# A change to a kernel

A Trainium2 kernel in raw Bass. Each change is traced through the code before it is run; then its result is given, and at the end why.

## The inputs

From the reference program:

~~~python
D_MODEL = 1024
BATCH = 1
SEQ = 512
DEPTH = 1
N_HEADS = 8
HEAD_DIM = 64
N_KV_GROUPS = 2
HEADS_PER_GROUP = N_HEADS // N_KV_GROUPS
ATTN_WIDTH = N_HEADS * HEAD_DIM
KV_WIDTH = N_KV_GROUPS * HEAD_DIM
CMP_BLOCK = 32
CMP_STRIDE = 16
CMP_HIDDEN = 128
SEL_BLOCK = 64
SEL_TOP = 16
WINDOW = 512
Q_CHUNK = 64
FORCE_BONUS = 1.0e4
NEG_INF = -1.0e30
CONV_CH = 512
CONV_WIDTH = 31
FFN_DIM = 2816
FFN_CONV_WIDTH = 3
NORM_EPS = 1e-6
IN_SIZES = (ATTN_WIDTH, KV_WIDTH, KV_WIDTH, KV_WIDTH, KV_WIDTH, KV_WIDTH, KV_WIDTH,
            3 * N_HEADS, 2 * CONV_CH, 2 * D_MODEL)
N_IN = sum(IN_SIZES)
DEPTH_2 = 2
GRID_W = 64
Q_BLOCK = 128
EPS = 1e-6
ROPE_THETA = 10000.0
A_HEADS = 8
A_KV_HEADS = 2
A_GROUPS = A_HEADS // A_KV_HEADS
A_Q = A_HEADS * HEAD_DIM
A_KV = A_KV_HEADS * HEAD_DIM
A_OUT = A_Q
B_HEADS = 8
B_NOPE = 64
B_ROPE = 32
B_V = 64
B_Q_LORA = 256
B_KV_LORA = 128
B_OUT = B_HEADS * B_V
C_HEADS = 16
C_KV_HEADS = 4
C_GROUPS = C_HEADS // C_KV_HEADS
WINDOW_2 = 128
def setup_inputs(seed=0):
    out = dict(first_inputs(seed))
    for name, value in second_inputs(seed + 1).items():
        if name != "x":
            out[name + "_2"] = value
    return out
def setup_inputs(seed=0):
    import zlib
    import numpy as np
    out = dict(_drawn_inputs(seed))
    spreads = {}
    factors = {'cmp_pe_k': 8.0,
     'cmp_pe_v': 2.926,
     'conv_dw_b': 3.756,
     'conv_ln_g': 2.813,
     'conv_ln_b': 7.92,
     'ffn_dw_b': 4.115,
     'norm_w_2': 8.0,
     'ada_b_2': 4.52,
     'a_q_norm_2': 8.0,
     'a_k_norm_2': 8.0,
     'b_q_lora_norm_2': 8.0,
     'b_kv_lora_norm_2': 8.0,
     'b_w_uq_2': 3.18,
     'b_w_uk_2': 3.374,
     'c_sink_2': 8.0,
     'final_norm_2': 2.842}
    for name, (base, spread) in spreads.items():
        noise = np.random.default_rng([zlib.crc32(name.encode()), seed]).standard_normal(out[name].shape)
        drawn = base * np.exp(spread * noise) if base else spread * noise
        out[name] = __import__('jax').numpy.asarray(drawn.astype(out[name].dtype))
    for name, factor in factors.items():
        out[name] = (out[name] * factor).astype(out[name].dtype)
    return out
~~~

## The kernel

This version passes the check below. Parts that the changes do not touch are left out, as marked.

~~~python
from contextlib import ExitStack
import numpy as np
import concourse.bass as bass
from concourse import mybir
F32 = mybir.dt.float32
F32R = mybir.dt.float32r
I32 = mybir.dt.int32
ACT = mybir.ActivationFunctionType
ALU = mybir.AluOpType
AX_X = mybir.AxisListType.X
P = 128
T = 512
TT = T // P
D = 1024
DC = D // P
# ... lines 16 to 25 left out
FFN = 2816
FC = FFN // P
# ... lines 28 to 31 left out
UNITS = (
# ... lines 33 to 50 left out
UNIT = {u: n for n, u in enumerate(UNITS)}
NU = len(UNITS)
WS = 5
# ... lines 54 to 68 left out
AB_FILL = [("ega", 3), ("egb", 0), ("egb", 1), ("egb", 2), ("egb", 3)]
# ... lines 70 to 75 left out
    a = p // 4 * 8 + p % 4
    return a, a + 4
def c_slope(h):
# ... lines 79 to 84 stand in the diff
def fa_first(i):
    return (i - 20) // 2 if 20 <= i < 36 and i % 2 == 0 else None
def ada_late(i):
# ... lines 88 to 92 left out
    def up(self, key, by=1):
        self.n += by
        self.found[(self.name, key)] = self.n
        return self.sem, by
    def at(self, key):
        return self.sem, self.known.get((self.name, key), 1)
class Banks:
    def __init__(self, tiles, signals, known, found):
        self.tiles, self.signals, self.known, self.found = tiles, signals, known, found
        self.last, self.turn = {}, {}
    def take(self, pe, pool, key):
        n = self.turn.get(pool, 0)
        self.turn[pool] = n + 1
        b = pool[n % len(pool)]
        if b in self.last:
            name, step = self.known.get(("freed", self.last[b]), ("sq_ready", "x"))
            pe.wait_ge(*self.signals[name].at(step))
        self.last[b] = key
        self.found[("bank", key)] = b
        return self.tiles[b]
    def of(self, key):
        return self.tiles[self.known.get(("bank", key), 0)]
    def freed(self, key, signal, step):
        self.found[("freed", key)] = (signal.name, step)
LIN, SC, TR, OB = (0, 1), (2, 3), (4, 5), (6, 7)
WIDE = LIN + SC
H_BANKS = (6, 7)
UP, CACT = (0, 1, 2, 3, 6, 7), (4, 5)
N_FILL, N_S, N_O = (0,), (1, 2), (3, 6)
EOUT_BANKS = (0, 1, 2)
AB_FILL_BANK, AB_S, AB_O = (0,), (1, 2), (3, 6)
C_FILL, C_S, C_T, C_O, C_R = (0, 3), (1, 2), (4, 5), (6,), (7,)
def program(nc, d, out, known):
    found = {}
    ctx = ExitStack()
    with ctx:
        def sb(name, cols, dt=F32):
            return ctx.enter_context(nc.sbuf_tensor(name, [P] + list(cols), dt))
# ... lines 131 to 134 left out
        bank = Banks([ctx.enter_context(nc.psum_tensor(f"bank{b}", [P, 512], F32)) for b in range(8)],
                     signals, known, found)
# ... lines 137 to 140 left out
        with nc.sbuf_tensor("first", [P, 16 * T], F32) as first_use:
            pass
        ysplit = sb("ysplit", [16, T], F32R)
        z = first_use[:, 8 * T:8 * T + CC * ZW].rearrange("p (c t) -> p c t", c=CC)
        ctap = first_use[:, 8 * T + CC * ZW:8 * T + CC * ZW + CC * TAPS].rearrange("p (c n) -> p c n", c=CC)
        def yhi(k):
            return ysplit[:, k // 4 * 8 + k % 4, :]
        def ylo(k):
            return ysplit[:, k // 4 * 8 + 4 + k % 4, :]
        whi = sb("whi", [WS, D], F32R)
        with nc.sbuf_tensor("raw", [P, WS, D], F32) as raw:
            pass
        wlo = sb("wlo", [WS, D], F32R)
        ident, ones = sb("ident", [P]), sb("ones", [2])
        cols = sb("cols", [NCOLS])
        stat = sb("stat", [24, 16])
        nmax, rsum, rinv = sb("nmax", [192]), sb("rsum", [192]), sb("rinv", [192])
        XB, AB = DC * T, 18048
        xbuf = sb("xbuf", [XB])
        with nc.sbuf_tensor("arena", [P, AB], F32) as arena:
# ... lines 161 to 167 stand in the diff
        xT = xbuf[:].rearrange("p (c t) -> p c t", c=DC)
        place = [0]
        def area(n, at=None):
            if at is not None:
                place[0] = at
            a = place[0]
            place[0] += n
            assert place[0] <= AB, place[0]
            return arena[:, a:a + n]
        def col(name, i=0, n=1):
            return cols[:, COLS[name][0] + i:COLS[name][0] + i + n]
# ... lines 179 to 188 left out
        tail = place[0]
# ... lines 190 to 195 left out
        hs = sb("hs", [2, T])
# ... lines 197 to 219 left out
        modc, modp = sb("modc", [2, 3 * DC]), sb("modp", [2, 3 * DC])
        sq_sum = {"n2": arena[:, tail + T:tail + 2 * T], "f": ua[:, 0, :], "e": ua[:, 1, :]}
        statf = stat[:].rearrange("p a b -> p (a b)")
        EY, EV = 256, 296
        def st40(at):
            return statf[:, at:at + 40]
        ecq = chunks(arena[:, 10 * T:12 * T], 2)
        area(NR, 0)
# ... lines 228 to 233 stand in the diff
        abt = area(4 * T).rearrange("p (s h n) -> p s h n", s=2, h=2)
        zero = area(T)
        eq = chunks(arena[:, ab_at:ab_at + 4 * T], 4)
# ... lines 237 to 239 left out
        late = first_use[:, 8 * T:16 * T]
        cosA, sinA = late[:, 0:T], late[:, T:2 * T]
        uq = late[:, 2 * T:2 * T + 1536].rearrange("p (k h m) -> p k h m", k=2, h=8)
        uk, uv = late[:, 2 * T + 1536:3 * T + 1536], late[:, 3 * T + 1536:4 * T + 1536]
        cosT = late[:, 7 * T:8 * T]
        vB = chunks(h_use[:, 0:4 * T], 4)
# ... lines 246 to 251 stand in the diff
        otmp = chunks(area(2 * T), 2)
        osgr = area(T)
        p3 = area(3 * 2 * 3 * P).rearrange("p (s h n) -> p s h n", s=3, h=2)
# ... lines 255 to 263 left out
        gn, fgn = sb("gn", [2, DC]), sb("fgn", [DC])
# ... lines 265 to 268 left out
        unit_done = signal("unit_done")
        pe_did = signal("pe_did")
# ... lines 271 to 274 left out
        act_did = signal("act_did")
# ... lines 276 to 278 left out
        dve_did = signal("dve_did")
# ... lines 280 to 289 left out
        tabload = signal("tabload")
# ... lines 291 to 310 left out
        def _(pe):
            mm = nc.tensor.matmul
            def h_parts(k):
# ... lines 314 to 320 stand in the diff
                def piece(k):
                    if k == 0:
                        pe.wait_ge(w_split.sem, u + 1)
                        state["b"] = bank.take(pe, pool, (name, i))
                    if first:
                        pe.wait_ge(*first(k))
                    b = state["b"]
                    hi, lo = src(k)
                    for part, (w, x) in enumerate(((whi, hi), (whi, lo), (wlo, hi))):
# ... lines 330 to 340 stand in the diff
                for tt in range(TT):
                    m = nc.tensor.transpose(b[:, tt * P:(tt + 1) * P], src[:, tt * P:(tt + 1) * P], ident[:, :])
                m.then_inc(*pe_did.up((name, i, "T")))
            def sums(name, c, n, src=None, ready=None, pool=TR):
                pe.wait_ge(*(ready(c) if ready else sq_ready.at((name, c))))
                if c == 0:
                    bank.take(pe, pool, (name, "sum"))
                b = bank.tiles[found[("bank", (name, "sum"))]]
                x = src[:, c, :] if src is not None else sqt[:, known.get(("sqslot", (name, c)), 0), :]
                for tt in range(TT):
                    m = mm(b[:, tt:tt + 1], x[:, tt * P:(tt + 1) * P], ones[:, 0:1],
                           start=(c == 0 and tt == 0), stop=(c == n - 1), skip_group_check=True)
                m.then_inc(*pe_did.up((name, "sum", c)))
# ... lines 354 to 366 left out
            def sums_once(name, pool=TR):
                b = bank.take(pe, pool, (name, "sum"))
                sums_of(name, b).then_inc(*pe_did.up((name, "sum")))
            def spread(name, c0, pool=TR, at=0):
                pe.wait_ge(*dve_did.at((name, "stat")))
                b = bank.take(pe, pool, (name, "spread"))
                for tt in range(TT):
                    m = mm(b[:, tt * P:(tt + 1) * P], stat[:, c0, at + tt:at + tt + 1].to_broadcast([P, P]),
                           ident[:, :], start=True, stop=True)
                m.then_inc(*pe_did.up((name, "spread")))
            def norm(name, c0=0):
                stats(name, DC)
                spread(name, c0)
# ... lines 380 to 402 left out
            def n_values(s):
# ... lines 404 to 407 left out
                b = bank.tiles[found[("bank", ("O", "N", s // TT))]]
                for kt in range(qt + 1):
                    for half in range(2):
                        m = mm(b[64 * half:64 * half + 64, qt * P:(qt + 1) * P],
                               vtok[:, kt, br * P + half * HD:br * P + half * HD + HD],
                               npt[:, s % 2, half, kt * P:(kt + 1) * P], start=(kt == 0), stop=(kt == qt),
                               skip_group_check=True)
# ... lines 415 to 483 left out
            for i in range(n + 4):
# ... lines 485 to 492 left out
                if i % TT == 0:
                    part = unit(*(("ga", i // TT) if i < n else ("gb", 0)), inline=False, pool=N_FILL)
# ... lines 495 to 516 left out
            for i in range(DC):
# ... lines 518 to 529 left out
                m.then_inc(*unit_done.up(u))
            for i in range(DC):
                unit("wout", i, first=(lambda k: dve_did.at(("m", k))) if i == 0 else None)
            for i in range(2 * FC):
                part = unit("up", i, src=y_parts, first=(lambda k: dve_did.at(("n2lo", k))) if i == 0 else None,
                            inline=False, pool=UP)
# ... lines 536 to 541 left out
            def down_block(i, n):
                b = bank.tiles[n]
                u = UNIT[("down", i)]
                hi, lo = h_parts(i % DC)
# ... lines 546 to 551 left out
            for i in range(FC):
# ... lines 553 to 555 left out
                for n in (2, 3, 6, 7, 4, 5, 1, 0) if i < LATE else ():
                    if i == 0:
                        bank.take(pe, (n,), ("down", n))
                    m = down_block(i, n)
# ... lines 560 to 566 stand in the diff
            for n in range(DC):
                for i in range(LATE, FC):
                    m = down_block(i, n)
                    if n == DC - 1:
# ... lines 571 to 579 stand in the diff
                    bank.take(pe, TR, ("qk", "sum"))
                b = bank.tiles[found[("bank", ("qk", "sum"))]]
                for tt in range(TT):
                    m = mm(b[:, tt * 10 + 2 * c:tt * 10 + 2 * c + 2],
# ... lines 584 to 598 stand in the diff
            head_sums(4)
            spread("ckv", 11)
            unit("ega", 0)
            pe.wait_ge(*dve_did.at(("qk", "stat")))
            b = bank.take(pe, TR, ("qk", "spread"))
# ... lines 604 to 608 left out
            m.then_inc(*pe_did.up(("qk", "spread")))
# ... lines 610 to 636 left out
            def ab_values(s):
# ... lines 638 to 641 left out
                b = bank.tiles[found[("bank", ("O", "AB", p))]]
                for kt in range(TT):
                    for half in range(2):
                        v = ev[:, kt, half * HD:half * HD + HD] if p < 4 \
                            else vB[:, kt, (2 * p - 8 + half) * HD:(2 * p - 7 + half) * HD]
                        m = mm(b[64 * half:64 * half + 64, qt * P:(qt + 1) * P], v,
                               abt[:, s % 2, half, kt * P:(kt + 1) * P], start=(kt == 0), stop=(kt == TT - 1),
                               skip_group_check=True)
# ... lines 650 to 659 left out
            def values_b(tt):
                if tt == 0:
                    pe.wait_ge(*dve_did.at("ckv"))
# ... lines 663 to 680 left out
            for i in range(n + 4):
# ... lines 682 to 695 left out
                if i < 2 * len(AB_FILL):
                    if i % 2 == 0:
                        part = unit(*AB_FILL[i // 2], inline=False, pool=AB_FILL_BANK)
                    for k in range(4):
                        part(i % 2 * 4 + k)
                for j, k0, k1 in EOUT_FIRST.get(i, ()):
                    if k0 == 0:
                        eout[j] = unit("eout", j, src=e_parts, first=lambda k: dve_did.at(("ey", k)), inline=False,
                                       pool=EOUT_BANKS)
                    for k in range(k0, k1):
                        eout[j](k)
            for j in range(len(eout)):
# ... lines 708 to 717 stand in the diff
                unit("ov", i)
            turn_unit("ov", 0, otmp[:, 0, :])
            unit("og", 0)
# ... lines 721 to 740 left out
            def c_values(i):
# ... lines 742 to 749 left out
                for kt in (qt - 1,) if qt < TT - 1 else (qt - 1, qt):
                    q0 = max(kt - 1, 0)
                    nq = min(kt + 1, TT - 1) - q0 + 1
                    for half in range(2):
                        g = p // 4 * 2 + half
                        m = mm(b[64 * half:64 * half + 64, q0 * P:(q0 + nq) * P], ov[:, kt, g * HD:(g + 1) * HD],
                               pt_c(p, half, kt, q0 - kt + 1, nq), start=(kt == 0), stop=(kt == TT - 1),
                               skip_group_check=True)
# ... lines 758 to 771 left out
            for i in range(n + 4):
                if i < n:
                    c_scores(i)
                if i < n - TT:
                    part = unit("og", i // TT + 1, inline=False, pool=C_FILL) if i % TT == 0 else part
# ... lines 777 to 816 left out
        def _(sp):
            for c in range(DC):
                sp.dma_start(xT[:, c, :], d["xT"][c]).then_inc(*xload[c].up(0, 16))
            sp.dma_start(cols[:, :], d["cols"]).then_inc(*loaded.up("cols", 16))
            def load(turn, s, wait):
                if wait:
                    sp.wait_ge(unit_done.sem, turn * WS + (s + 1 - WS))
                u = turn * WS + s
                src = d["w"][bass.ds(u, 1)] if wait else d["w"][u:u + 1]
                sp.dma_start(raw[:, s, :], src.rearrange("a p n -> (a p) n")).then_inc(landed[s].sem, 16)
# ... lines 827 to 833 left out
            for i in range(DC):
                sp.wait_ge(*dve_did.at(("res", i)))
                sp.dma_start(out[i], xT[:, i, :]).then_inc(*stored.up(i, 16))
            sp.wait_ge(*stored.at(DC - 1))
        @block.scalar
        def _(act):
            A = nc.scalar.activation
            sqn = [0]
            def square(name, c, src, ready, scale=1.0):
                s = sqn[0] % 2
                if sqn[0] >= 2:
                    act.wait_ge(*sqkeys[sqn[0] - 2])
                found[("sqslot", (name, c))] = s
                if name in sq_sum and c == DC - 1:
                    sqkeys.append(pe_did.at(("fe" if name in "fe" else name, "sum")))
                elif name in sq_sum:
                    sqkeys.append(dve_did.at((name, "acc", c)))
                else:
                    sqkeys.append(pe_did.at((name, "sum", c)))
                sqn[0] += 1
                if ready is not None:
                    act.wait_ge(*ready)
                A(sqt[:, s, :], src, ACT.Square, scale=scale).then_inc(*sq_ready.up((name, c)))
            sqkeys = []
            def root(name, n=TT):
# ... lines 859 to 866 stand in the diff
                    else:
                        A(hhi[:, c, :], h_bank(c), ACT.Identity, bias=shift(c))\
                            .then_inc(*act_did.up((name, "hhi", c)))
            for c in range(DC):
                square("n1", c, xT[:, c, :], xload[c].at(0))
# ... lines 872 to 879 left out
            act.wait_ge(*dve_did.at(("n1", "hs", DC - 1)))
            act.dma_start(w1v, d["w1"][1].rearrange("p (j m) -> p j m", m=P)).then_inc(*w1v_load.up(("w1", 1), 16))
            for c in range(CC):
                act.wait_ge(*unit_done.at(UNIT[("conv", 2 * c + 1)]))
# ... lines 884 to 888 left out
            def q_evac(i):
                act.wait_ge(*unit_done.at(UNIT[("q", i)]))
                A(qkr[:, i, :], bank.of(("q", i))[:, :], ACT.Copy, scale=col("qsn", i))\
                    .then_inc(*act_did.up(("q", i)))
            for i in K_ORDER:
                act.wait_ge(*unit_done.at(UNIT[("k", i)]))
# ... lines 895 to 898 left out
            for i in range(4):
                if i == 2:
                    act.wait_ge(*dve_did.at("cubic"))
                    A(gel[:, 0, 256:256 + 4 * NCP], gel[:, 0, 128:128 + 4 * NCP], ACT.Tanh,
                      scale=0.7978845608028654).then_inc(*act_did.up("gelu"))
                if i == 3:
                    q_evac(0)
                if i < 3:
                    act.wait_ge(*unit_done.at(UNIT[("tok", i)]))
                    A(tokbuf(i), bank.of(("tok", i))[:, :], ACT.Copy).then_inc(*act_did.up(("tok", i, "copy")))
# ... lines 909 to 1008 left out
            for i in range(DC):
                act.wait_ge(*dve_did.at(("m", i)))
                act.dma_start(xT[:, i, :], d["xT"][i]).then_inc(*xload[i].up(1, 16))
            act.dma_start(cact, d["c"]).then_inc(*c_load.up("c", 16))
            for i in range(DC):
                square("n2", i, xT[:, i, :], dve_did.at(("x1", i)))
                A(yhi(i), xT[:, i, :], ACT.Copy, scale=col("n2g", i)).then_inc(*act_did.up(("n2hi", i)))
            act.wait_ge(*c_load.at("c"))
            A(ada[:, 0, :], cact, ACT.Tanh, scale=0.5).then_inc(*act_did.up("cact"))
            act.wait_ge(*pe_did.at(("n2", "spread")))
            A(spread2, bank.of(("n2", "spread"))[:, :], ACT.Copy).then_inc(*act_did.up("spread2"))
            bank.freed(("n2", "spread"), act_did, "spread2")
            def ffn_conv(i):
# ... lines 1022 to 1024 left out
                A(ua[:, i % 4, :], bank.of(("up", i))[:, :], ACT.Identity,
                  scale=col("ffw", order_up(i) * 3 + 2), bias=col("ffb", order_up(i)))\
# ... lines 1027 to 1031 left out
            def fa_high(i):
                if i >= DC:
                    act.wait_ge(*unit_done.at(UNIT[("down", i - DC)]))
                act.wait_ge(*dve_did.at(("fs", i)))
                A(hhi[:, i % DC, :], fa[:, i, :], ACT.Copy, scale=0.5).then_inc(*act_did.up(("fhi", i)))
# ... lines 1037 to 1052 left out
            ffn_tanh(FC - 1)
            ada_load(ADA_UP + 1)
            for i in range(DC, FC):
                fa_high(i)
                for j in ada_late(i):
# ... lines 1058 to 1071 stand in the diff
            def square_unit(name, i, key, c):
                act.wait_ge(*unit_done.at(UNIT[(name, i)]))
                square(key, c, bank.of((name, i))[:, :], None)
            def tok_evac(name, i, dst):
                act.wait_ge(*pe_did.at((name, i, "T")))
                A(dst, bank.of((name, i, "T"))[:, :].rearrange("p (t n) -> p t n", t=TT), ACT.Copy)\
                    .then_inc(*act_did.up((name, i)))
                bank.freed((name, i, "T"), act_did, (name, i))
            def squared(name, i, key, c, dst, scale):
                act.wait_ge(*unit_done.at(UNIT[(name, i)]))
# ... lines 1082 to 1089 stand in the diff
            for i in range(4):
                squared("eq", i, "qk", i, eq[:, i, :], col("qn"))
            squared("ek", 0, "qk", 4, ek[:, :], col("kn"))
            evac("ev", 0, evtmp, key=("ev", 0, "copy"))
            bank.freed(("ev", 0), act_did, ("ev", 0, "copy"))
            def gate_tanh(name, i):
                act.wait_ge(*unit_done.at(UNIT[(name, i)]))
                A(esg[:, i + (4 if name == "egb" else 0), :], bank.of((name, i))[:, :], ACT.Tanh, scale=0.5)\
                    .then_inc(*act_did.up((name, i)))
            def q_high(c):
                act.wait_ge(*dve_did.at(("eq", c)))
                A(qkr[:, c, :], eq[:, c, :], ACT.Copy).then_inc(*act_did.up(("eqhi", c)))
# ... lines 1102 to 1108 left out
            A(qkr[:, 8, :], ek, ACT.Copy).then_inc(*act_did.up("ekhi"))
            gate_tanh("ega", 1)
            gate_tanh("ega", 2)
            def ab_exp(s):
                p, qt = ab_steps[s]
                for half in range(2):
                    x = n_col(p, half, qt)
                    act.wait_ge(*sm_ready.at(("AB", s)))
                    A(abp[:, s % 3, half, :], abp[:, s % 3, half, :], ACT.Exp, bias=nmax[:, x:x + 1],
                      scale=ab_scale(p, half, qt), accum_out=rsum[:, x:x + 1]).then_inc(*p_ready.up(("AB", s, half)))
# ... lines 1119 to 1126 left out
            def prep_copy(name, i, dst, rows):
                act.wait_ge(*pe_did.at((name, i)))
                A(dst, bank.of((name, i))[0:rows, :], ACT.Copy).then_inc(*act_did.up((name, i)))
                bank.freed((name, i), act_did, (name, i))
            n = len(ab_steps)
            for i in range(n + 7):
# ... lines 1133 to 1147 left out
                if i >= 8 and (i - 8) % TT == 0:
                    p = (i - 8) // TT
                    act.wait_ge(*dve_did.at(("AB", "y", p)))
# ... lines 1151 to 1162 stand in the diff
                evac("ov", i, otmp[:, i, :], key=("ov", i, "copy"))
                bank.freed(("ov", i), act_did, ("ov", i, "copy"))
            for i in range(2):
                tok_evac("ov", i, ov[:, :, i * P:(i + 1) * P])
            def og_evac(i):
                act.wait_ge(*unit_done.at(UNIT[("og", i)]))
                if i >= 3:
                    act.wait_ge(*dve_did.at(("C", "sgr", i - 3)))
                A(osg[:, i % 3, :], bank.of(("og", i))[:, :], ACT.Tanh, scale=0.5).then_inc(*act_did.up(("og", i)))
            def c_exp(i):
                p, qt = c_steps[i]
                w = c_window(qt)[1] * P
                for half in range(2):
                    x = c_col(p, half, qt)
                    act.wait_ge(*sm_ready.at(("C", i, half)))
                    A(p3[:, i % 3, half, 0:w], p3[:, i % 3, half, 0:w], ACT.Exp, bias=nmax[:, x:x + 1],
                      scale=-1.0, accum_out=rsum[:, x:x + 1]).then_inc(*p_ready.up(("C", i, half)))
# ... lines 1180 to 1190 left out
            for i in range(n + 5):
# ... lines 1192 to 1202 left out
                if i >= 8 and (i - 8) % TT == 0:
                    p = (i - 8) // TT
                    act.wait_ge(*dve_did.at(("C", "y", p)))
                    A(yhi(p), otmp[:, p % 2, :], ACT.Copy, scale=0.5).then_inc(*act_did.up(("C", "yhi", p)))
# ... lines 1207 to 1210 left out
        def _(dve):
            V = nc.vector
            def link(ins):
                ins.then_inc(*dve_did.up(("link", dve_did.n)))
                dve.wait_ge(dve_did.sem, dve_did.n)
# ... lines 1216 to 1219 left out
            def inverse_root(y, b, n, key=None):
                v, t = b[:, 128:128 + n], b[:, 192:192 + n]
                if key in ROOTS:
                    V.reciprocal(t, v).then_inc(*dve_did.up((key, "square")))
# ... lines 1224 to 1230 left out
            def rstd(name, c0, scale):
                b = bank.of((name, "sum"))
                link(V.tensor_scalar(b[:, 128:128 + TT], b[:, 0:TT], scale, EPS, ALU.mult, ALU.add))
                inverse_root(stat[:, c0, 0:TT], b, TT, name)
                bank.freed((name, "sum"), dve_did, ("link", dve_did.n - 1))
                found[("dve_did", (name, "stat"))] = dve_did.n
            def add_square(name, c):
                x = sqt[:, known.get(("sqslot", (name, c)), 0), :]
                dve.wait_ge(*sq_ready.at((name, c)))
                if c:
                    dve.wait_ge(*dve_did.at((name, "acc", c - 1)))
# ... lines 1242 to 1251 stand in the diff
                        V.scalar_tensor_tensor(h_bank(c), src(c), gain(c), b[:, :], ALU.mult, ALU.mult)\
                            .then_inc(*dve_did.up((name, "hs", c)))
                        if c == DC - 1:
                            bank.freed((name, "spread"), dve_did, (name, "hs", c))
                    if c >= 1:
                        k = c - 1
                        dve.wait_ge(*act_did.at((name, "hhi", k)))
                        if shift is None:
                            V.tensor_tensor(hlo[:, k, :], h_bank(k), hhi[:, k, :].bitcast(F32),
                                            ALU.subtract).then_inc(*dve_did.up((name, "h", k)))
                        else:
# ... lines 1263 to 1268 stand in the diff
                h_split(name, src, gain, shift)
            link(V.memset(z[:, :, 0:TAPS - 1], 0.0))
            dve.wait_ge(*loaded.at("cols"))
            link(V.tensor_scalar(ctap, col("dww", 0, CC * TAPS).rearrange("p (c n) -> p c n", c=CC), 0.5, None,
                                 ALU.mult))
            norm("n1", lambda c: col("n1g", c))
# ... lines 1275 to 1393 left out
                    V.tensor_tensor_reduce(np_[:, s % 3, half, 0:L], bank.of(("S", "N", s, half))[:, 0:L],
                                           dist[:, T - L:T], -n_slope(i + 4 * half), 3.0e38, ALU.add, ALU.min,
                                           nmax[:, x:x + 1]).then_inc(*sm_ready.up(("N", s, half)))
# ... lines 1397 to 1404 left out
            def n_out(p):
# ... lines 1406 to 1408 left out
                dst = nacc(i) if b == 0 else hs[:, 0, :]
# ... lines 1410 to 1551 left out
            def fa_low(i):
                dve.wait_ge(*act_did.at(("fhi", i)))
                V.scalar_tensor_tensor(hlo[:, i % DC, :], fa[:, i, :], 0.5, hhi[:, i % DC, :].bitcast(F32),
                                       ALU.mult, ALU.subtract).then_inc(*dve_did.up(("fa", i)))
            def ffn_scale(i):
                dve.wait_ge(*unit_done.at(UNIT[("up", i)]))
# ... lines 1558 to 1590 left out
            def modulation():
                dve.wait_ge(*dve_did.at(("ada", 6 * DC - 1)))
                mod = modc[:].rearrange("p l c -> p (l c)")
                link(V.tensor_tensor(mod, mod, col("adab", 0, 6 * DC), ALU.add))
                link(V.tensor_tensor(mod, mod, modp[:].rearrange("p l c -> p (l c)"), ALU.add))
                for layer in range(2):
# ... lines 1597 to 1602 stand in the diff
                fa_low(i)
                for j in ada_late(i):
                    ada_unit(j)
            for i in range(DC):
                if i < DC - 1:
                    dve.wait_ge(*pe_did.at(("down", i)))
                else:
                    dve.wait_ge(*unit_done.at(UNIT[("down", FC - 1)]))
                V.tensor_tensor(xT[:, i, :], xT[:, i, :], bank.of(("down", i))[:, :], ALU.add)\
# ... lines 1612 to 1619 stand in the diff
                dve.wait_ge(*pe_did.at((name, "spread")))
                for c in range(DC):
                    V.scalar_tensor_tensor(xT[:, c, :], xT[:, c, :], gain(c), bank.of((name, "spread"))[:, :],
                                           ALU.mult, ALU.mult).then_inc(*dve_did.up((key, c)))
                bank.freed((name, "spread"), dve_did, (key, DC - 1))
            dve.wait_ge(*pe_did.at(("fe", "sum")))
            b = bank.of(("fe", "sum"))
            v, w = b[:, 128:128 + 2 * TT], stat[:, 2, 0:TT]
            link(V.tensor_scalar(v[:, 0:TT], b[:, 0:TT], 1.0 / D, EPS, ALU.mult, ALU.add))
            link(V.tensor_scalar(w, v[:, 0:TT], EPS * D, None, ALU.mult))
            link(V.tensor_tensor(w, b[:, TT:2 * TT], w, ALU.add))
            link(V.tensor_scalar(v[:, TT:2 * TT], w, 1.0 / D, None, ALU.mult))
            inverse_root(stat[:, 0, 0:2 * TT], b, 2 * TT, "fe")
# ... lines 1633 to 1639 stand in the diff
                                       ALU.mult, ALU.mult).then_inc(*dve_did.up(("xn", c)))
            bank.freed(("f", "spread"), dve_did, ("xn", DC - 1))
            def rope(x, t, cos, sin, last):
# ... lines 1643 to 1647 left out
            dve.wait_ge(*pe_did.at(("cq", "sum", 1)))
            rstd("cq", 8, 1.0 / 256)
            link(V.tensor_scalar(stat[:, 9, 0:TT], stat[:, 8, 0:TT], 96.0 ** -0.5, None, ALU.mult))
            dve.wait_ge(*pe_did.at(("ckv", "sum", 0)))
            rstd("ckv", 11, 1.0 / P)
            dve.wait_ge(*tabload.at("all"))
# ... lines 1654 to 1656 left out
            dve.wait_ge(*pe_did.at(("qk", "sum", 4)))
# ... lines 1658 to 1662 left out
            dve.wait_ge(*pe_did.at(("ckv", "spread")))
            V.tensor_tensor(eckv[:, :], eckv[:, :], bank.of(("ckv", "spread"))[:, :], ALU.mult)\
                .then_inc(*dve_did.up("ckv"))
            bank.freed(("ckv", "spread"), dve_did, "ckv")
            dve.wait_ge(*act_did.at(("ek", 0)))
            dve.wait_ge(*pe_did.at(("qk", "spread")))
# ... lines 1669 to 1682 left out
            V.tensor_tensor(qkr[:, 9, :], ek, qkr[:, 8, :].bitcast(F32), ALU.subtract).then_inc(*dve_did.up("eklo"))
# ... lines 1684 to 1694 left out
                    link(V.tensor_tensor_reduce(abp[:, s % 3, half, :], bank.of(("S", "AB", s, half))[:, :], zero, 1.0,
                                                -3.0e38, ALU.add, ALU.max, nmax[:, x + half:x + half + 1]))
# ... lines 1697 to 1716 left out
                V.tensor_tensor(sgr, bank.of(("AB", "R", p))[:, :], esg[:, p, :], ALU.mult)\
# ... lines 1718 to 1727 left out
            for i in range(n + 7):
# ... lines 1729 to 1744 left out
                if i >= 9 and (i - 9) % TT == 0:
                    p = (i - 9) // TT
                    hi, lo = (yhi(p), ylo(p)) if p < 4 else (qkr[:, p - 4, :], qkr[:, p, :])
                    dve.wait_ge(*act_did.at(("AB", "yhi", p)))
                    V.scalar_tensor_tensor(lo, sqt[:, p % 2, :], 0.5, hi.bitcast(F32), ALU.mult, ALU.subtract)\
                        .then_inc(*dve_did.up(("ey", p)))
            def residual(name, i, layer, key):
                dve.wait_ge(*unit_done.at(UNIT[(name, i)]))
                V.scalar_tensor_tensor(xT[:, i, :], bank.of((name, i))[:, :], modc[:, layer, 2 * DC + i:2 * DC + i + 1],
                                       xT[:, i, :], ALU.mult, ALU.add).then_inc(*dve_did.up((key, i)))
                bank.freed((name, i), dve_did, (key, i))
# ... lines 1756 to 1763 stand in the diff
                V.scalar_tensor_tensor(lo, bank.of((name, i))[:, :], scale, hi.bitcast(F32), ALU.mult, ALU.subtract)\
                    .then_inc(*dve_did.up((name + "lo", i)))
                bank.freed((name, i), dve_did, (name + "lo", i))
            for i in range(DC):
                low("oq", i, yhi(i), ylo(i), col("qsc", i))
# ... lines 1769 to 1779 left out
                    V.tensor_tensor_reduce(p3[:, i % 3, half, 0:nk * P], bank.of(("S", i, half))[:, 0:nk * P],
                                           distC[:, j0:j0 + nk * P], -c_slope(h), nsink[:, h:h + 1],
                                           ALU.add, ALU.min, nmax[:, x:x + 1])\
# ... lines 1783 to 1790 left out
                V.tensor_copy(pt_cols(p, 1, qt), bank.of(("T", i, 1))[:, 0:nk * P].rearrange("p (k n) -> p k n", k=nk))\
# ... lines 1792 to 1845 left out
def kernel(**inputs):
# ... lines 1847 to 1851 left out
        return np.concatenate(blocks, axis=1)
    w_in = a["w_in"][0]
    at = np.cumsum([0, 512, 128, 128, 128, 128, 128, 128, 24, 1024, 2048])
    col = lambda w, start, n=P: w[:, start:start + n]
    pair = lambda w, start, h0, h1: cat(col(w, start + h0 * HD, HD), col(w, start + h1 * HD, HD))
    up, down = a["ffn_w_up"][0], a["ffn_w_down"][0]
# ... lines 1858 to 1941 left out
    cosA, sinA = np.cos(angA), np.sin(angA) * sign
    cosT, sinT = np.cos(angT), np.sin(angT) * sign
# ... lines 1944 to 1961 left out
~~~

## The check

Each version is built for the chip and then run in the instruction-level simulator with its race detector on. The run must end, and the outputs must be finite and agree with the reference within bounds. A version can fail by a data race, a semaphore race, a deadlock, NaN or inf, wrong values, a read of memory that it has not written, or a refusal by the build. The simulator fills memory that was never written with NaN and refuses most reads of bytes that still belong to an earlier tile.

## Change 1, to the kernel above

~~~diff
--- before.py
+++ after.py
@@ -79,6 +79,8 @@
     return 2.0 ** (-8.0 * (h + 1) / C_HEADS)
 def order_up(i):
     return i // 2 + (i % 2) * FC
+RAW_BANKS, BIAS_BANK = (0, 1, 2), (3,)
+RAW_E, RAW_O = (("ecq", 0), ("ecq", 1), ("eckv", 0)), (("oq", 0), ("oq", 1), ("oq", 2))
 ROOTS = ("n1", "fe", "o", "z")
 ADA_AT = 4
 ADA_UP = 2 * FC - ADA_AT
@@ -161,7 +163,7 @@
             pass
         NR = 12 * T + 4 * NCP
         split_r = sb("split_r", [NR], F32R)
-        sb("arena_rest", [AB - NR])
+        arena_r = sb("arena_rest", [AB - NR], F32R)
         okr = split_r[:, 0:4 * T].rearrange("p (c t) -> p c t", c=4)
         qkr = split_r[:, 0:12 * T].rearrange("p (c t) -> p c t", c=12)
         kcmp = split_r[:, 12 * T:NR].rearrange("p (c n) -> p c n", c=2)
@@ -228,6 +230,7 @@
         ev = area(TT * P).rearrange("p (t n) -> p t n", t=TT)
         eckv, ekr = area(T), area(T)
         sinT = area(T)
+        esg_at = place[0]
         esg = chunks(area(8 * T), 8)
         ab_at = place[0]
         abp = area(6 * T).rearrange("p (s h n) -> p s h n", s=3, h=2)
@@ -246,6 +249,13 @@
         QF = [h_use[:, 4 * T:5 * T], h_use[:, 5 * T:6 * T], arena[:, 8 * T:9 * T], arena[:, 9 * T:10 * T]]
         KF = [h_use[:, 6 * T:7 * T], h_use[:, 7 * T:8 * T], cosA, sinA]
         sgr, ropet = hs[:, 0, :], hs[:, 1, :]
+        rsb = hs[:, 0, :]
+        shr = sb("shr", [2, DC, 2], F32R)
+        rawb = statf[:, 340:346]
+        def raw_e(k):
+            return yhi(k), ylo(k)
+        def raw_o(k):
+            return ysplit[:, 8 + k, :], arena_r[:, esg_at - NR + k * T:esg_at - NR + (k + 1) * T]
         area(4 * T, 0)
         ov = area(TT * 256).rearrange("p (t n) -> p t n", t=TT)
         osg = chunks(area(3 * T), 3)
@@ -314,7 +324,7 @@
                 return hhi[:, k, :], hlo[:, k, :]
             def y_parts(k):
                 return yhi(k), ylo(k)
-            def unit(name, i, src=h_parts, first=None, inline=True, pool=WIDE):
+            def unit(name, i, src=h_parts, first=None, inline=True, pool=WIDE, tail=None):
                 u = UNIT[(name, i)]
                 s = u % WS
                 state = {}
@@ -330,11 +340,33 @@
                         m = mm(b[:, :], w[:, s, k * P:(k + 1) * P], x,
                                start=(k == 0 and part == 0), stop=(k == DC - 1 and part == 2))
                     if k == DC - 1:
+                        if tail:
+                            m = tail(s)
                         m.then_inc(*unit_done.up(u))
                 if inline:
                     for k in range(DC):
                         piece(k)
                 return piece
+            def bias(tag, layer, j, s):
+                if j == 0:
+                    bank.take(pe, BIAS_BANK, (tag, "bias"))
+                b = bank.tiles[BIAS_BANK[0]]
+                for k in range(DC):
+                    for w in (whi, wlo):
+                        m = mm(b[:, 2 * j:2 * j + 2], w[:, s, k * P:(k + 1) * P], shr[:, layer, k, :],
+                               start=(k == 0 and w is whi), stop=(k == DC - 1 and w is wlo), skip_group_check=True)
+                return m
+            def raw_units(tag, layer, units, src, sums_, spread_):
+                def after_first(s):
+                    sums_()
+                    return bias(tag, layer, 0, s)
+                unit(*units[0], src=src, first=lambda k: dve_did.at((tag, "rlo", k)), pool=RAW_BANKS, tail=after_first)
+                part = unit(*units[1], src=src, inline=False, pool=RAW_BANKS, tail=lambda s: bias(tag, layer, 1, s))
+                for k in range(DC):
+                    part(k)
+                    if k == 3:
+                        spread_()
+                unit(*units[2], src=src, pool=RAW_BANKS, tail=lambda s: bias(tag, layer, 2, s))
             def turn_unit(name, i, src):
                 pe.wait_ge(*act_did.at((name, i, "copy")))
                 b = bank.take(pe, TR, (name, i, "T"))
@@ -560,7 +592,7 @@
                 if i < LATE:
                     m.then_inc(*unit_done.up(u))
             def double_sums():
-                b = bank.take(pe, (0,), ("fe", "sum"))
+                b = bank.take(pe, TR, ("fe", "sum"))
                 for half, name in enumerate(("f", "e")):
                     m = sums_of(name, b, half * TT)
                 m.then_inc(*pe_did.up(("fe", "sum")))
@@ -571,9 +603,6 @@
                         m.then_inc(*unit_done.up(UNIT[("down", i)]))
                     elif i == FC - 1:
                         m.then_inc(*pe_did.up(("down", n)))
-            double_sums()
-            spread("e", 0, at=TT)
-            spread("f", 0)
             def head_sums(c):
                 pe.wait_ge(*sq_ready.at(("qk", c)))
                 if c == 0:
@@ -584,15 +613,15 @@
                            sqt[:, known.get(("sqslot", ("qk", c)), 0), tt * P:(tt + 1) * P], sel2[:, :],
                            start=(c == 0 and tt == 0), stop=(c == 4), skip_group_check=True)
                 m.then_inc(*pe_did.up(("qk", "sum", c)))
-            unit("ecq", 0, first=lambda k: dve_did.at(("e", "h", k)))
-            unit("ecq", 1)
+            raw_units("e", 0, RAW_E, raw_e, double_sums, lambda: spread("e", 0, at=TT))
+            spread("f", 0)
+            unit("ekr", 0, first=lambda k: dve_did.at(("e", "h", k)))
             sums("cq", 0, 2)
-            unit("eckv", 0)
             sums("cq", 1, 2)
-            unit("ekr", 0)
-            sums("ckv", 0, 1)
             for c in range(5):
                 unit(*(("eq", c) if c < 4 else ("ek", 0)))
+                if c == 0:
+                    sums("ckv", 0, 1)
                 if c:
                     head_sums(c - 1)
             unit("ev", 0)
@@ -708,10 +737,9 @@
                 eout[j](DC - 1)
             for i in range(len(eout), DC):
                 unit("eout", i, src=e_parts)
-            sums_once("o")
-            spread("o", 0)
-            for i in range(DC):
-                unit("oq", i, first=(lambda k: dve_did.at(("o", "h", k))) if i == 0 else None)
+            raw_units("o", 1, RAW_O, raw_o, lambda: sums_once("o"), lambda: spread("o", 0))
+            for i in range(len(RAW_O), DC):
+                unit("oq", i, first=(lambda k: dve_did.at(("o", "h", k))) if i == len(RAW_O) else None)
             for i in range(2):
                 unit("ok", i)
             for i in range(2):
@@ -859,8 +887,19 @@
                 b = bank.of((name, "sum"))
                 act.wait_ge(*dve_did.at((name, "square")))
                 A(stat[:, 0, 0:n], b[:, 192:192 + n], ACT.Sqrt).then_inc(*act_did.up((name, "root")))
-            def h_high(name, n=DC, shift=None):
-                for c in range(n):
+            def raw_high(tag, c, src, gain, ready):
+                act.wait_ge(*ready)
+                A(src(c)[0], xT[:, c, :], ACT.Copy, scale=gain).then_inc(*act_did.up((tag, "rhi", c)))
+            def rms_copy(tag):
+                act.wait_ge(*pe_did.at((tag, "spread")))
+                A(rsb, bank.of((tag, "spread"))[:, :], ACT.Copy).then_inc(*act_did.up((tag, "rsb")))
+            def raw_add(unit_, x):
+                act.wait_ge(*dve_did.at((*unit_, "scaled")))
+                b = bank.of(unit_)[:, :]
+                A(b, b, ACT.Identity, bias=rawb[:, x:x + 1]).then_inc(*act_did.up((*unit_, "added")))
+                act.wait_ge(*act_did.at((*unit_, "added")))
+            def h_high(name, first=0, n=DC, shift=None):
+                for c in range(first, n):
                     act.wait_ge(*dve_did.at((name, "hs", c)))
                     if shift is None:
                         A(hhi[:, c, :], h_bank(c), ACT.Copy).then_inc(*act_did.up((name, "hhi", c)))
@@ -1058,14 +1097,11 @@
                     if j + 2 < 6 * DC:
                         ada_load(j + 2)
             for i in range(DC):
-                square("f", i, xT[:, i, :], dve_did.at(("x2", i)))
+                raw_high("e", i, raw_e, fgn[:, i:i + 1], dve_did.at(("x2", i)))
+                square("f", i, xT[:, i, :], None)
                 square("e", i, xT[:, i, :], None, scale=col("fg", i))
-            act.wait_ge(*unit_done.at(UNIT[("down", FC - 1)]))
-            for dst, name in ((cosA, "cosA"), (sinA, "sinA"), (cosT, "cosT"), (sinT, "sinT"), (uk, "uk"), (uv, "uv")):
-                act.dma_start(dst, d[name]).then_inc(*tabload.up(name, 16))
-            act.dma_start(late[:, 2 * T:2 * T + 1536], d["uq"]).then_inc(*tabload.up("all", 16))
             root("fe", 2 * TT)
-            h_high("e", shift=lambda c: modc[:, 0, c:c + 1])
+            rms_copy("e")
             def evac(name, i, dst, func=ACT.Copy, scale=1.0, key=None):
                 act.wait_ge(*unit_done.at(UNIT[(name, i)]))
                 A(dst, bank.of((name, i))[:, :], func, scale=scale).then_inc(*act_did.up(key or (name, i)))
@@ -1082,8 +1118,17 @@
                 square(key, c, bank.of((name, i))[:, :], None)
                 evac(name, i, dst, ACT.Copy, scale)
                 bank.freed((name, i), act_did, (name, i))
-            for i in range(2):
-                squared("ecq", i, "cq", i, ecq[:, i, :], col("cqg", i))
+            e_shift = lambda c: modc[:, 0, c:c + 1]
+            raw_add(RAW_E[0], 0)
+            squared("ecq", 0, "cq", 0, ecq[:, 0, :], col("cqg", 0))
+            h_high("e", 0, 3, e_shift)
+            raw_add(RAW_E[1], 1)
+            squared("ecq", 1, "cq", 1, ecq[:, 1, :], col("cqg", 1))
+            h_high("e", 3, DC, e_shift)
+            raw_add(RAW_E[2], 2)
+            for dst, name in ((cosA, "cosA"), (sinA, "sinA"), (cosT, "cosT"), (sinT, "sinT"), (uk, "uk"), (uv, "uv")):
+                act.dma_start(dst, d[name]).then_inc(*tabload.up(name, 16))
+            act.dma_start(late[:, 2 * T:2 * T + 1536], d["uq"]).then_inc(*tabload.up("all", 16))
             squared("eckv", 0, "ckv", 0, eckv[:, :], col("ckvg"))
             evac("ekr", 0, ekr[:, :])
             bank.freed(("ekr", 0), act_did, ("ekr", 0))
@@ -1151,12 +1196,18 @@
                     A(yhi(p) if p < 4 else qkr[:, p - 4, :], sqt[:, p % 2, :], ACT.Copy, scale=0.5)\
                         .then_inc(*act_did.up(("AB", "yhi", p)))
             for i in range(DC):
-                square("o", i, xT[:, i, :], dve_did.at(("x3", i)))
+                raw_high("o", i, raw_o, gn[:, 1, i:i + 1], dve_did.at(("x3", i)))
+                square("o", i, xT[:, i, :], None)
             root("o")
-            h_high("o", shift=lambda c: modc[:, 1, c:c + 1])
+            rms_copy("o")
+            o_shift = lambda c: modc[:, 1, c:c + 1]
             act.dma_start(distC, d["distC"]).then_inc(*tabload.up("distC", 16))
             for i in range(DC):
+                if i < len(RAW_O):
+                    raw_add(RAW_O[i], 3 + i)
                 evac("oq", i, yhi(i), scale=col("qsc", i))
+                if i < 2:
+                    h_high("o", 3 * i, (3, DC)[i], o_shift)
             for i in range(2):
                 evac("ok", i, okr[:, i, :])
             for i in range(2):
@@ -1242,10 +1293,23 @@
                     V.tensor_tensor(sq_sum[name], sq_sum[name], x, ALU.add).then_inc(*dve_did.up((name, "acc", c)))
                 else:
                     V.tensor_copy(sq_sum[name], x).then_inc(*dve_did.up((name, "acc", c)))
-            def h_split(name, src, gain, shift=None):
+            def raw_low(tag, c, src, gain):
+                hi, lo = src(c)
+                dve.wait_ge(*act_did.at((tag, "rhi", c)))
+                V.scalar_tensor_tensor(lo, xT[:, c, :], gain, hi.bitcast(F32), ALU.mult, ALU.subtract)\
+                    .then_inc(*dve_did.up((tag, "rlo", c)))
+            def raw_scale(tag, unit_, j, x):
+                dve.wait_ge(*unit_done.at(UNIT[unit_]))
+                link(V.tensor_reduce(rawb[:, x:x + 1], bank.of((tag, "bias"))[:, 2 * j:2 * j + 2], AX_X, ALU.add))
+                if j == 2:
+                    bank.freed((tag, "bias"), dve_did, ("link", dve_did.n - 1))
+                dve.wait_ge(*act_did.at((tag, "rsb")))
+                b = bank.of(unit_)[:, :]
+                V.tensor_tensor(b, b, rsb, ALU.mult).then_inc(*dve_did.up((*unit_, "scaled")))
+            def h_split(name, src, gain, shift=None, first=0, n=DC + 1):
                 dve.wait_ge(*pe_did.at((name, "spread")))
                 b = bank.of((name, "spread"))
-                for c in range(DC + 1):
+                for c in range(first, n):
                     if c < DC:
                         if c >= 2:
                             dve.wait_ge(*dve_did.at((name, "h", c - 2)))
@@ -1263,6 +1327,13 @@
                             V.scalar_tensor_tensor(hlo[:, k, :], h_bank(k), shift(k),
                                                    hhi[:, k, :].bitcast(F32), ALU.add, ALU.subtract)\
                                 .then_inc(*dve_did.up((name, "h", k)))
+            def raw_split(tag, units, x, gain, shift):
+                src = lambda c: xT[:, c, :]
+                raw_scale(tag, units[0], 0, x)
+                h_split(tag, src, gain, shift, 0, 3)
+                raw_scale(tag, units[1], 1, x + 1)
+                h_split(tag, src, gain, shift, 3)
+                raw_scale(tag, units[2], 2, x + 2)
             def norm(name, gain, src=lambda c: xT[:, c, :], scale=1.0 / D, shift=None):
                 dve.wait_ge(*pe_did.at((name, "sum", DC - 1) if name == "n1" else (name, "sum")))
                 rstd(name, 0, scale)
@@ -1597,6 +1668,8 @@
                     link(V.scalar_tensor_tensor(gn[:, layer, :], modc[:, layer, DC:2 * DC], 1.0,
                                                 col("nw", layer * DC, DC), ALU.add, ALU.mult))
                 link(V.tensor_tensor(fgn[:, :], gn[:, 0, :], col("fg", 0, DC), ALU.mult))
+                link(V.tensor_copy(shr[:, :, :, 0], modc[:, :, 0:DC]))
+                link(V.tensor_tensor(shr[:, :, :, 1], modc[:, :, 0:DC], shr[:, :, :, 0].bitcast(F32), ALU.subtract))
             for i in range(DC, FC):
                 if i == DC + 9:
                     modulation()
@@ -1612,8 +1685,10 @@
                     .then_inc(*dve_did.up(("x2", i)))
                 bank.freed(("down", i), dve_did, ("x2", i))
                 if i:
+                    raw_low("e", i - 1, raw_e, fgn[:, i - 1:i])
                     add_square("f", i - 1)
                     add_square("e", i - 1)
+            raw_low("e", DC - 1, raw_e, fgn[:, DC - 1:DC])
             def norm_in_place(name, gain, key):
                 dve.wait_ge(*pe_did.at((name, "sum")))
                 rstd(name, 0, 1.0 / D)
@@ -1633,7 +1708,7 @@
             bank.freed(("fe", "sum"), dve_did, ("link", dve_did.n - 1))
             for name in ("e", "f"):
                 found[("dve_did", (name, "stat"))] = dve_did.n
-            h_split("e", lambda c: xT[:, c, :], lambda c: fgn[:, c:c + 1], shift=lambda c: modc[:, 0, c:c + 1])
+            raw_split("e", RAW_E, 0, lambda c: fgn[:, c:c + 1], lambda c: modc[:, 0, c:c + 1])
             dve.wait_ge(*pe_did.at(("f", "spread")))
             for c in range(DC):
                 V.scalar_tensor_tensor(xT[:, c, :], xT[:, c, :], col("fg", c), bank.of(("f", "spread"))[:, :],
@@ -1756,8 +1831,12 @@
             for i in range(DC):
                 residual("eout", i, 0, "x3")
                 if i:
+                    raw_low("o", i - 1, raw_o, gn[:, 1, i - 1:i])
                     add_square("o", i - 1)
-            norm("o", lambda c: gn[:, 1, c:c + 1], shift=lambda c: modc[:, 1, c:c + 1])
+            raw_low("o", DC - 1, raw_o, gn[:, 1, DC - 1:DC])
+            dve.wait_ge(*pe_did.at(("o", "sum")))
+            rstd("o", 0, 1.0 / D)
+            raw_split("o", RAW_O, 3, lambda c: gn[:, 1, c:c + 1], lambda c: modc[:, 1, c:c + 1])
             link(V.tensor_scalar(nsink[:, :], col("sink", 0, C_HEADS), -1.0, None, ALU.mult))
             def low(name, i, hi, lo, scale):
                 dve.wait_ge(*act_did.at((name, i)))
~~~

### Trace

1. Hunks in order.
 - RAW_BANKS (0,1,2), BIAS_BANK (3,) and the unit lists are added.
 - `arena_rest` becomes `arena_r`, F32R. `esg_at` records a column.
 - New `rsb` = hs[:,0], `shr` [2,8,2] F32R, `rawb` = statf 340:346, and views `raw_e`, `raw_o`.
 - PE: `unit` gains `tail`; `bias` and `raw_units` are new; "fe" sum moves to TR; e order changes and the ckv sum moves behind eq 0; o uses `raw_units`.
 - ACT: `raw_high`, `rms_copy`, `raw_add`, split `h_high`; table DMAs move later; the o loop changes.
 - DVE: `raw_low`, `raw_scale`, ranged `h_split`, `raw_split`, fills of `shr`, calls in the e and o residual loops.

2. Algebra. The old value is W^T(x*g*r + shift). The new one is (W^T(x*g))*r + W^T shift. `raw_high` and `raw_low` split x*g into hi and lo, `raw_scale` multiplies by the spread in `rsb`, and `raw_add` adds `rawb`. In `bias` each k runs whi and wlo against two columns (shift hi, shift lo), and `tensor_reduce` sums them. Layer 0 goes with e and 1 with o. The values agree.

3. Who writes `shr`, `fgn` and `gn` before use? `modulation()` runs on DVE at i = DC+9, before any x2. ACT waits x2 and PE waits `rlo`, both later DVE increments, and each write in `modulation` shown is a `link`. The operands of `bias` are F32R on both sides with N = 2. Closed.

4. Storage for e. `yhi(k)`/`ylo(k)` were read by the up units. `raw_high` waits `("x2", i)`, which waits for down matmuls; the Trainium skill (TensorE page) says matmuls complete in program order, so the up reads are over. Later writers of ysplit in AB come after these units.

5. Storage for o. eout reads p < 4 from slots 0..3 and 4..7, the rest from qkr. Raw hi uses slots 8..15, so k = 0 takes 8 and k = 7 takes 15: disjoint. Evac of oq 4 writes slot 8 only after `unit_done` oq 4, past the raw reads. Raw lo overlies esg, whose last DVE readers are the AB gate products, earlier on DVE. The area offset esg_at - NR is at least 2048 and the 4096 columns were already inside the arena.

6. Could C-stage tiles overlie raw lo while PE reads it? p3 is written after S matmuls, which follow oq 2 on PE. `distC` is DMAed after `rms_copy("o")`, while oq 1 and oq 2 may still read; its placement line is left out, so nothing is concluded.

7. `rsb`. ACT writes after the spread. DVE's reads wait `rsb`. Later sgr writes by DVE follow those reads. For o, the spread depends on the DVE stat, behind all AB uses. ACT reads the spread bank, and `h_split` starts only after `raw_scale` has waited `rsb`, so the two readers of that bank are ordered.

8. `h_split` ranges. First call c = 0,1,2 produces hs 0..2 and h 0,1. Second call c = 3..8: c = 3 waits h 1, writes hs 3, then takes k = 2; c = 8 handles k = 7. ACT does hhi 0..2, then 3..7. DVE's scale of unit 1 waits for PE, whose unit 1 needs the spread and y. No cycle here. The o loop calls (0,3) and (3,8) in the same order.

9. Square slots. The last f and e squares key on fe sum, issued in the tail before `unit_done` of ecq 0, so squared ecq 0 finds it. Squared eckv needs slot key ("cq","sum",0), which PE now issues after ekr. If ekr's WIDE bank were eckv's bank 2, PE would wait for ACT's eckv evac and ACT for cq sum 0: a cycle. The WIDE turn at ekr depends on unit calls left out. With another bank (ecq 0, ecq 1 or bias) the freeing events do not depend on the cq sum. Open, unproved.

10. Bank takes. Banks 0,1,2,3 were down banks, each freed by x2. fe sum and e spread use the two TR banks, and f spread reuses fe's bank after the DVE link. The bias bank is freed by the link at j == 2, whose key dve_did.n - 1 matches `link`. RAW_BANKS equals EOUT_BANKS as a tuple, so the turn is shared; rotation stays consistent because `take` checks `last`.

11. Bias bank 3 while partly read. After unit 0, DVE reads columns 0:2; PE's bias 1 writes columns 2:4 with start. Does anything order them? PE waits only the stat before the spread, and the reduce comes after the stat, so no wait covers it. The same holds for the reduce of columns 2:4 against bias 2 in columns 4:6. Bytes are disjoint. The PSUM page says start clears bits over the bank, not data, so finished columns keep their values. It also says a simultaneous PE write and VectorE read of one bank collide.

12. Distance in time for step 11. The reduce of j = 0 issues straight after the stat; PE still has the spread (4 matmuls) and 12 matmuls of 512 columns before bias 1. For j = 1 the reduce follows three h pieces, while PE has 24 matmuls of 512 columns, about 5 µs at 216 ns each, before bias 2. Overlap looks unlikely, yet no semaphore forbids it.

13. On raw_add. It rewrites the unit bank in place after `scaled`, then waits its own `added` before square or evac reads. `low("oq")` waits the later ACT evac. Both accesses are ordered. `rawb` columns 340:346 clear EV + 40 = 336.

14. Moved table DMAs wait later than before, after `raw_add` of eckv, which implies all down units; rope still waits `tabload`. `h_high` gained `first` before `n`; the calls left out cannot be judged. The ckv sum after eq 0 finds its square, since ACT issues it before the eq squares.

15. Weighing. No byte is shown to be accessed unordered, values agree, and visible waits form no cycle unless ekr lands on bank 2. The riskiest new access is the bias-bank read beside later bias writes: disjoint columns, separated by 12 and 24 long matmuls. A bank-level complaint is the leading failure, then a hang at ekr. The forecast leans to a pass, closed by the column offset `2 * j:2 * j + 2` and the wait on `UNIT[unit_]`.

Verdict before the run: it passes the check (chance of passing: 62 in 100).

### Result

The version failed with a data race.

~~~text
PsumBankConflict: PSUM bank conflict (core 0): PE WRITE(bank3) and the earlier DVE READ(bank3) both use PSUM bank 3, partitions 0-31, and nothing orders them: the earlier instruction is DVE instruction #910 and engine PE is only synchronized with DVE instructions through #909.
Prior Instruction I-11240 : DVE TensorReduce wait:S[unit_done]>=118 out=[dt.float32@stat_set+340:[[384, 128], [1, 1]]] in=[dt.float32@bank3_set:[[512, 128], [1, 2]]] op=AluOpType.add axis=AxisListType.X  update:S[dve_did]++1
Current Instruction I-4363 :  PE Matmult out=[dt.float32@bank3_set+2:[[512, 128], [1, 2]]] in=[dt.float32r@shr_set:[[32, 128], [1, 2]], dt.float32r@whi_set+3072:[[5120, 128], [1, 128]]] start_tensor_calc=True stop_tensor_calc=False tile_size=(128, 128) tile_position=(0, 0) 
~~~

## Trying a fix

Step 11 found this: DVE #910, I-11240, is the j = 0 `tensor_reduce` of bank3 columns 0:2, and I-4363 is PE's first matmul of `bias` j = 1 at bank3+2. PE is synchronized only through #909, hence no wait covers the read.

~~~diff
--- before.py
+++ after.py
@@ -351,4 +351,6 @@
                 if j == 0:
                     bank.take(pe, BIAS_BANK, (tag, "bias"))
+                else:
+                    pe.wait_ge(*dve_did.at((tag, "bias", j - 1)))
                 b = bank.tiles[BIAS_BANK[0]]
                 for k in range(DC):
@@ -1304,4 +1306,5 @@
                 if j == 2:
                     bank.freed((tag, "bias"), dve_did, ("link", dve_did.n - 1))
+                found[("dve_did", (tag, "bias", j))] = dve_did.n
                 dve.wait_ge(*act_did.at((tag, "rsb")))
                 b = bank.of(unit_)[:, :]
~~~

PE now waits for the completed reduce of j - 1 before it writes the bias bank again, for both tags and both later units. Each awaited reduce needs only the previous unit, the spread and, for j = 1, the first h pieces, all of which PE issued earlier, so the wait closes no cycle. The main risk is one the first fault hid: `ekr` may land on the bank of `eckv` and hang, as step 9 says. Chance of passing: 66 in 100.

The patched version deadlocked.

~~~text
DeadlockException: Deadlock detected!
simulate(): machine quiescent with 22 timeline(s) still parked — deadlock:
  core 0 I-11300: parked on SemWait { wait: SyncWait { sync_type: semaphore, id: 109, ant_name: Some("pe_did"), wait_mode: sem_ge_imm, wait_value: Some(46), wait_reg: None }, receive_overhead_ns: 7 }
  core 0 I-11302: parked on DeviceAcquire { device: Engine { engine: DVE, component: WAIT_STAGE }, role: OTHER, parts: DeviceParts { mask: 65535, mode: 0 } }
  core 0 I-11304: parked on DeviceAcquire { device: Engine { engine: DVE, component: WAIT_STAGE }, role: OTHER, parts: DeviceParts { mask: 65535, mode: 0 } }
  core 0 I-11306: parked on DeviceAcquire { device: Engine { engine: DVE, component: WAIT_STAGE }, role: OTHER, parts: DeviceParts { mask: 65535, mode: 0 } }
[cut]
~~~

### A second try, on top of the first

The race is gone: the message names no PSUM conflict, and the first cause held. A hang it hid now shows, likely the one step 9 left open; the cut message names no line for I-11300, parked on pe_did 46, very likely DVE's wait for ("cq", "sum", 1). PE would stand at `unit("ekr", 0)`, whose WIDE turn likely gives bank 2. That bank last held ("eckv", 0), freed only by ACT's evac in `squared("eckv", ...)`. The square there first waits for key ("cq", "sum", 0), two squares back, and the change set that sum behind `ekr` on PE. So PE waits for ACT and ACT for PE. A repair can issue the cq sums before `ekr` takes its bank; this holds whichever WIDE bank comes up, where another pool would only shift the turns.

~~~diff
--- before.py
+++ after.py
@@ -618,7 +618,7 @@
             raw_units("e", 0, RAW_E, raw_e, double_sums, lambda: spread("e", 0, at=TT))
             spread("f", 0)
-            unit("ekr", 0, first=lambda k: dve_did.at(("e", "h", k)))
             sums("cq", 0, 2)
             sums("cq", 1, 2)
+            unit("ekr", 0, first=lambda k: dve_did.at(("e", "h", k)))
             for c in range(5):
                 unit(*(("eq", c) if c < 4 else ("ek", 0)))
~~~

The cq sums need only ACT's squares of ecq 0 and ecq 1 and the TR bank of the e spread, freed by DVE's last hs. ACT and DVE reach all of these without `ekr`, so the square of eckv can run and free bank 2. The ckv sum may stay behind eq 0, since only later squares wait for it. What remains is the o half, not yet reached: `distC` or another left-out placement might overlie the raw low parts that PE still reads. Chance of passing: 72 in 100.

The patched version passed the check.

The run confirms both orders together; the patched version was not run on a chip. The patch cures the race and the hang and keeps the raw units and their biases. It takes back one reordering of the change: `ekr` again follows both cq sums, as before the change. That `ekr` drew bank 2 stays a guess at left-out lines. "another pool would only shift the turns" is false: `BIAS_BANK` is freed independently of the cq sum. "all of which PE issued earlier" is false: DVE and ACT make the h pieces. "since only later squares wait for it" is false as well: DVE waits for `("ckv", "sum", 0)` before `rstd("ckv", 11, 1.0 / P)`, though PE can still issue that sum, because no bank that `ekr` or `eq` 0 can draw has a release that depends on it.

## Why change 1 failed

The deciding rule is in the Trainium skill's PSUM page and in the race message alike: order two engines by bank and quadrant; disjoint columns do not help. Before the change no bias bank existed, and in the printed lines PE took a bank for its next holder through `take` and `freed`. The change takes bank 3 once for three biases, at `j == 0`, and frees it at `j == 2`, so PE waits for neither of the two DVE reads in between.

For the hang the rule is that an in-order engine must not stand before work that its own wait depends on. The old order issued cq sum 0 before `unit("eckv", 0)`, so ACT could always free the bank of `eckv`.

On a chip nothing orders the bank 3 pair either. If they overlap, the page gives `PSUM_COLLISION`, status 1004 and wrong data. Intervening matmuls make overlap for j = 0 unlikely; not run on a chip.

The trace in hindsight. Step 11 reached the race and even cited the collision of a PE write with a VectorE read. Steps 12 and 15 went wrong. Step 12 replaced an order by an estimate of time, "Overlap looks unlikely", although the race detector asks only for an order. Step 15 then called the case closed by "the column offset `2 * j:2 * j + 2`", against the page's rule to guard by bank and quadrant. The single `take` and the late `freed`, both printed, settle it before any run.

The step 12 count for j = 0 stands: 12 matmuls follow the spread at `k == 3`. It bounds no DVE delay, and the j = 1 reduce also stands behind ACT waits in `h_split`.

Step 9 described the cycle at ekr and left it open. The first try's run deadlocked, and moving the two cq sums in front of ekr ended that, which fits the cycle; the bank itself was never printed. Without the WIDE turn the printed lines show the risk but do not decide it: ACT's release of eckv depends on cq sum 0, which PE issues after ekr. Step 15 ranked the two risks in the order in which they appeared, yet leaned to a pass.

To carry over. When a change packs several results into one PSUM bank and another engine reads them one by one, look for a semaphore from each read to the next write of that bank and quadrant. Disjoint columns and long gaps in time are not an order. When a change moves work later on an engine, check that no `take` now in front of that work waits for a bank whose release depends on it.
